# Start-up loading of the transposed input and its first high half, and the order of work on the SP, scalar and vector engines around the final output projection

A Trainium2 kernel in raw Bass, reviewed for correctness before it was run.

## The reference

~~~python
import jax, jax.numpy as jnp
from jax import lax
import numpy as np
D_MODEL = 1024
BATCH = 1
SEQ = 256
DEPTH = 2
EXPAND = 2
D_INNER = EXPAND * D_MODEL
POOL_WINDOWS = (2, 4, 8, 16)
N_POOL_GROUPS = len(POOL_WINDOWS)
POOL_GROUP_DIM = D_INNER // N_POOL_GROUPS
HEAD_DIM = 128
N_HEADS = D_INNER // HEAD_DIM
MOBA_BLOCK = 256
MOBA_TOPK = 3
Q_CHUNK = 16
ROPE_THETA = 10000.0
EPS = 1e-6
N_MIXERS = 2
kernel_name = "hybrid_pool_moba_gated"
def rms_norm(x, g):
    xf = x.astype(jnp.float32)
    y = xf * lax.rsqrt(jnp.mean(xf * xf, axis=-1, keepdims=True) + EPS)
    return (y * g.astype(jnp.float32)).astype(x.dtype)
def rope(x):
    S = x.shape[2]
    inv = ROPE_THETA ** (-jnp.arange(0, HEAD_DIM, 2, dtype=jnp.float32) / HEAD_DIM)
    ang = jnp.arange(S, dtype=jnp.float32)[:, None] * inv[None, :]
    cos, sin = jnp.cos(ang), jnp.sin(ang)
    xf = x.astype(jnp.float32)
    x1, x2 = xf[..., : HEAD_DIM // 2], xf[..., HEAD_DIM // 2:]
    out = jnp.concatenate([x1 * cos - x2 * sin, x2 * cos + x1 * sin], axis=-1)
    return out.astype(x.dtype)
def pool_mixer(u, w_pool, pool_scale):
    B, S, _ = u.shape
    uf = u.astype(jnp.float32).reshape(B, S, N_POOL_GROUPS, POOL_GROUP_DIM)
    cs = jnp.cumsum(uf, axis=1)
    pos = jnp.arange(1, S + 1, dtype=jnp.float32)
    outs = []
    for g, w in enumerate(POOL_WINDOWS):
        cg = cs[:, :, g]
        lag = jnp.pad(cg, ((0, 0), (w, 0), (0, 0)))[:, :S]
        cnt = jnp.minimum(pos, float(w))[None, :, None]
        outs.append((cg - lag) / cnt - uf[:, :, g])
    pooled = jnp.stack(outs, axis=2).astype(u.dtype)
    mixed = jnp.einsum('bsgc,gcd->bsgd', pooled, w_pool).reshape(B, S, D_INNER)
    return mixed * pool_scale
def pool_layer(x, norm_g, w_in, w_pool, pool_scale, w_out):
    h = rms_norm(x, norm_g)
    u, z = jnp.split(h @ w_in, 2, axis=-1)
    y = pool_mixer(u, w_pool, pool_scale) * jax.nn.silu(z)
    return x + y @ w_out
def moba_attention(q, k, v):
    B, H, S, dh = q.shape
    nb = -(-S // MOBA_BLOCK)
    pad = nb * MOBA_BLOCK - S
    kp = jnp.pad(k, ((0, 0), (0, 0), (0, pad), (0, 0)))
    vp = jnp.pad(v, ((0, 0), (0, 0), (0, pad), (0, 0)))
    kb = kp.reshape(B, H, nb, MOBA_BLOCK, dh)
    vb = vp.reshape(B, H, nb, MOBA_BLOCK, dh)
    k_mean = jnp.mean(kb.astype(jnp.float32), axis=3)
    q_blk = jnp.arange(S) // MOBA_BLOCK
    gate = jnp.einsum('bhsd,bhnd->bhsn', q.astype(jnp.float32), k_mean)
    past = jnp.arange(nb)[None, :] < q_blk[:, None]
    gate = jnp.where(past, gate, -jnp.inf)
    n_sel = min(MOBA_TOPK, nb)
    _, sel = lax.top_k(gate, n_sel)
    sel_valid = sel < q_blk[:, None]
    nc = S // Q_CHUNK
    def to_chunks(t):
        return jnp.moveaxis(t.reshape(B, H, nc, Q_CHUNK, *t.shape[3:]), 2, 0)
    scale = HEAD_DIM ** -0.5
    gather = jax.vmap(jax.vmap(lambda blocks, idx: blocks[idx]))
    def chunk_fn(args):
        c, qc, selc, validc = args
        start = c * Q_CHUNK
        own = start // MOBA_BLOCK
        k_own = lax.dynamic_slice_in_dim(kp, own * MOBA_BLOCK, MOBA_BLOCK, axis=2)
        v_own = lax.dynamic_slice_in_dim(vp, own * MOBA_BLOCK, MOBA_BLOCK, axis=2)
        q_pos = start + jnp.arange(Q_CHUNK)
        k_pos = own * MOBA_BLOCK + jnp.arange(MOBA_BLOCK)
        s_own = jnp.einsum('bhqd,bhkd->bhqk', qc, k_own).astype(jnp.float32) * scale
        s_own = jnp.where(k_pos[None, :] <= q_pos[:, None], s_own, -jnp.inf)
        k_sel = gather(kb, selc)
        v_sel = gather(vb, selc)
        s_sel = jnp.einsum('bhqd,bhqnkd->bhqnk', qc, k_sel).astype(jnp.float32) * scale
        s_sel = jnp.where(validc[..., None], s_sel, -jnp.inf)
        s = jnp.concatenate([s_own, s_sel.reshape(B, H, Q_CHUNK, n_sel * MOBA_BLOCK)], axis=-1)
        p = jax.nn.softmax(s, axis=-1).astype(v.dtype)
        p_own = p[..., :MOBA_BLOCK]
        p_sel = p[..., MOBA_BLOCK:].reshape(B, H, Q_CHUNK, n_sel, MOBA_BLOCK)
        return (jnp.einsum('bhqk,bhkd->bhqd', p_own, v_own)
                + jnp.einsum('bhqnk,bhqnkd->bhqd', p_sel, v_sel))
    out = lax.map(chunk_fn, (jnp.arange(nc), to_chunks(q), to_chunks(sel), to_chunks(sel_valid)))
    return jnp.moveaxis(out, 0, 2).reshape(B, H, S, dh)
def moba_layer(x, norm_g, w_in, q_norm, k_norm, w_out):
    B, S, _ = x.shape
    h = rms_norm(x, norm_g)
    q, k, v, z = jnp.split(h @ w_in, 4, axis=-1)
    def heads(t):
        return t.reshape(B, S, N_HEADS, HEAD_DIM).transpose(0, 2, 1, 3)
    q = rope(rms_norm(heads(q), q_norm))
    k = rope(rms_norm(heads(k), k_norm))
    v = heads(v)
    o = moba_attention(q, k, v).transpose(0, 2, 1, 3).reshape(B, S, D_INNER)
    return x + (o * jax.nn.silu(z)) @ w_out
def setup_inputs(seed: int = 0) -> dict:
    key = jax.random.key(seed)
    ks = jax.random.split(key, 12)
    f32 = jnp.float32
    nrm = jax.random.normal
    x = nrm(ks[0], (BATCH, SEQ, D_MODEL), f32)
    norm0 = 1.0 + 0.02 * nrm(ks[1], (D_MODEL,), f32)
    w_in0 = nrm(ks[2], (D_MODEL, 2 * D_INNER), f32) * D_MODEL ** -0.5
    w_pool0 = nrm(ks[3], (N_POOL_GROUPS, POOL_GROUP_DIM, POOL_GROUP_DIM), f32) * POOL_GROUP_DIM ** -0.5
    pool_scale0 = 1.0 + 0.02 * nrm(ks[4], (D_INNER,), f32)
    w_out0 = nrm(ks[5], (D_INNER, D_MODEL), f32) * D_INNER ** -0.5
    norm1 = 1.0 + 0.02 * nrm(ks[6], (D_MODEL,), f32)
    w_in1 = nrm(ks[7], (D_MODEL, 4 * D_INNER), f32) * D_MODEL ** -0.5
    q_norm1 = 1.0 + 0.02 * nrm(ks[8], (HEAD_DIM,), f32)
    k_norm1 = 1.0 + 0.02 * nrm(ks[9], (HEAD_DIM,), f32)
    w_out1 = nrm(ks[10], (D_INNER, D_MODEL), f32) * D_INNER ** -0.5
    return {"x": x,
            "norm0": norm0, "w_in0": w_in0, "w_pool0": w_pool0,
            "pool_scale0": pool_scale0, "w_out0": w_out0,
            "norm1": norm1, "w_in1": w_in1, "q_norm1": q_norm1,
            "k_norm1": k_norm1, "w_out1": w_out1}
def reference(x, norm0, w_in0, w_pool0, pool_scale0, w_out0,
              norm1, w_in1, q_norm1, k_norm1, w_out1):
    layers = (
        (pool_layer, (norm0, w_in0, w_pool0, pool_scale0, w_out0)),
        (moba_layer, (norm1, w_in1, q_norm1, k_norm1, w_out1)),
    )
    for i in range(DEPTH):
        layer_fn, params = layers[i]
        x = layer_fn(x, *params)
    return x
_drawn_inputs = setup_inputs
def setup_inputs(seed=0):
    import zlib
    import numpy as np
    out = dict(_drawn_inputs(seed))
    spreads = {}
    factors = {'norm0': 3.919, 'pool_scale0': 6.169, 'norm1': 8.0, 'q_norm1': 8.0, 'k_norm1': 8.0}
    for name, (base, spread) in spreads.items():
        noise = np.random.default_rng([zlib.crc32(name.encode()), seed]).standard_normal(out[name].shape)
        drawn = base * np.exp(spread * noise) if base else spread * noise
        out[name] = __import__('jax').numpy.asarray(drawn.astype(out[name].dtype))
    for name, factor in factors.items():
        out[name] = (out[name] * factor).astype(out[name].dtype)
    return out
~~~

## The kernel before

This version passed the check below.

Parts that the change does not touch are left out, as marked.

~~~python
from contextlib import ExitStack
import numpy as np
import concourse.bass as bass
from concourse import mybir
F32 = mybir.dt.float32
F32R = mybir.dt.float32r
ALU = mybir.AluOpType
ACT = mybir.ActivationFunctionType
AX_X = mybir.AxisListType.X
P = 128
Q = 32
MOVED = 16 * (P // Q)
SEQ = 256
D_MODEL = 1024
D_INNER = 2048
HEAD_DIM = 128
POOL_WINDOWS = (2, 4, 8, 16)
ROPE_THETA = 10000.0
EPS = 1e-6
TT = SEQ // P
KD = D_MODEL // P
KI = D_INNER // P
COLS = 512
GK = 4
GROUPS = D_INNER // COLS
HPG = COLS // HEAD_DIM
RING = 4
EDGE = max(POOL_WINDOWS)
PADDED = EDGE + SEQ
WARM_UP = 15
MASKED = -1e30
NO_MAX = -3.4e38
OUT0_ORDER = [(0, 0), (1, 0), (0, 1), (1, 1), (0, 2), (0, 3), (1, 2), (1, 3)]
LAYER0 = [(what, g, j) for g in range(GROUPS) for what in "uz" for j in range(2)]
LAYER0.insert(LAYER0.index(("z", 1, 0)), ("mix", 0, 0))
LAYER0 += [("mix", g, 0) for g in range(1, GROUPS)]
LAYER0 += [("out", half, q) for half, q in OUT0_ORDER]
GRANULE = {what: n for n, what in enumerate(LAYER0)}
LAST_OF = {(what, i): n for (what, i, _), n in GRANULE.items()}
PRODUCT = {what: i for i, what in enumerate(sorted(LAST_OF, key=LAST_OF.get))}
N_OUT0 = GRANULE["out", 0, 0]
N_L1 = len(LAYER0)
MIX_BANKS = (2, 0, 1, 3)
N_OUT1 = N_L1 + 8 * GROUPS
N_END = N_OUT1 + 8
OUT1_ORDER = [(0, 0), (0, 1), (1, 0), (1, 1), (0, 2), (1, 2), (0, 3), (1, 3)]
C_COS = 0
C_SIN = C_COS + TT * HEAD_DIM
C_END = C_SIN + TT * HEAD_DIM
# ... lines 50 to 73 left out
def bass_hybrid_trunk(nc, x, w_in0, w_pool0, w_out0, w_in1, w_out1, xT_in, gains_in, qk_gains, table, edge_table,
                      out):
    with ExitStack() as ctx:
        def sb(name, shape, dt=F32):
            return ctx.enter_context(nc.sbuf_tensor(name, shape, dt))
        def sem(name):
            return ctx.enter_context(nc.semaphore(name))
# ... lines 81 to 127 left out
        zeros = k_s[:, 1, COLS - P:]
        xT = wide[:, :, :].rearrange("p t n -> p (t n)")[:, 2 * D_MODEL:].rearrange("p (k s) -> p k s", k=KD)
        sqT = ysb[:, :, :, :].rearrange("p b t n -> p (b t n)")
        quarters = wide[:, :, :].rearrange("p t n -> p (t n)").rearrange("p (c t n) -> p c t n", c=4, t=TT)
# ... lines 132 to 137 left out
        staged = wide[:, :, :].rearrange("p t n -> p (t n)")
        gain_q = staged[:, C_END:C_END + HEAD_DIM]
        gain_k = staged[:, C_END + HEAD_DIM:C_END + 2 * HEAD_DIM]
        acc = [[ctx.enter_context(nc.psum_tensor(f"acc{b}{t}", [P, COLS], F32)) for t in range(TT)] for b in range(2)]
        aux = [ctx.enter_context(nc.psum_tensor(f"aux{i}", [P, COLS], F32)) for i in range(4)]
        banks = acc + [aux[0:2], aux[2:4]]
        zeros_made = sem("zeros_made")
        raw_landed = [sem(f"raw_landed{i}") for i in range(RING)]
        ident_made, gains_landed = sem("ident_made"), sem("gains_landed")
        edges_landed, table_landed = sem("edges_landed"), sem("table_landed")
        diag_made, rstd_spread, rstd_b_made = sem("diag_made"), sem("rstd_spread"), sem("rstd_b_made")
        pooled_made = sem("pooled_made")
        x_landed, xT_landed = sem("x_landed"), [sem(f"xT_landed{b}") for b in range(KD // 2)]
        piece_landed = [[sem(f"piece_landed{n}{k}") for k in range(GK - 1)] for n in range(2)]
        piece_hi, piece_split = sem("piece_hi"), sem("piece_split")
        h0_hi, h0_split = sem("h0_hi"), sem("h0_split")
        half_hi = [sem("half_hi0"), sem("half_hi1")]
        half_split = sem("half_split")
        hi_made = sem("hi_made")
        w_split = sem("w_split")
        w_used = sem("w_used")
        tile0_ready = sem("tile0_ready")
        tables_made, u_made = sem("tables_made"), sem("u_made")
        sqT_made, sqT_summed = sem("sqT_made"), sem("sqT_summed")
        sumT_made, mean_made = sem("sumT_made"), sem("mean_made")
        sumsq_made, rstd_made = sem("sumsq_made"), sem("rstd_made")
        h_turned, h_hi, h_split = sem("h_turned"), sem("h_hi"), sem("h_split")
        pooled_hi, pooled_split = sem("pooled_hi"), sem("pooled_split")
# ... lines 166 to 185 left out
        between = [nc.dram_tensor(f"between{i}", (P, TT * COLS), F32, kind="Internal").ap() for i in range(3 + GROUPS)]
        p_between = [nc.dram_tensor(f"p_between{h}", (P, 3 * P), F32, kind="Internal").ap() for h in range(HPG)]
# ... lines 188 to 206 left out
        def _(sp):
            def load(slot, src, n=None):
                if n is not None:
                    sp.wait_ge(w_split, n - RING + 1)
                sp.dma_start(raw[:, slot, :].rearrange("p (k n) -> p k n", k=GK), src).then_inc(raw_landed[slot], 16)
            def load_layer0(n):
# ... lines 213 to 245 left out
            for n in range(RING, N_L1):
                load_layer0(n)
                for g in range(GROUPS):
                    if n == LAST_OF["mix", g] + 7:
                        store_y0(g)
                    if n == LAST_OF["mix", g] + 8:
                        fetch_y0(g)
                        if g == 0:
                            sp.dma_start(xs[:, :, :], x[0].rearrange("(t p) n -> p t n", p=P)).then_inc(x_landed, 16)
            def store_q(g):
                sp.wait_ge(qk_blocked[0], g + 1)
# ... lines 257 to 269 left out
            def store_y1(g):
                sp.wait_ge(y1_blocked, g + 1)
                sp.wait_ge(y1T_landed, MOVED * g)
                store_blocks(between[2], y1_blocks, y1_stored)
            def fetch_y1(g):
                sp.wait_ge(y1_stored, 16 * (g + 1))
                fetch_blocks(y1_blocks, between[2], y1T_landed)
            def store_p(g, h):
                sp.wait_ge(p_blocked, HPG * g + h + 1)
                if g > 0:
                    sp.wait_ge(p_landed, MOVED * (HPG * (g - 1) + h + 1))
                store_blocks(p_between[h], p_blocks[:, h, :], p_stored)
            def fetch_p(g, h):
                sp.wait_ge(p_stored, 16 * (HPG * g + h + 1))
                fetch_blocks(p_blocks[:, h, :], p_between[h], p_landed, n=3 * Q)
            def moves(g, j):
                attend = 0 < g < GROUPS
                if (g, j) == (GROUPS, 0):
                    store_p(g - 1, 0)
                if j == 0 and g >= 2:
                    fetch_y1(g - 2)
                if (g, j) == (GROUPS, 0):
                    fetch_p(g - 1, 0)
                if j == 1 and attend:
                    store_p(g - 1, 0)
                if j == 2:
                    if attend:
                        fetch_p(g - 1, 0)
                        store_p(g - 1, 1)
                        fetch_p(g - 1, 1)
                    if g < GROUPS:
                        store_q(g)
                    if attend:
                        store_p(g - 1, 2)
                if j == 3:
                    if g < GROUPS:
                        fetch_q(g)
                    if attend:
                        fetch_p(g - 1, 2)
                        store_p(g - 1, 3)
                if j == 4 and attend:
                    fetch_p(g - 1, 3)
                if j == 5 and g < GROUPS:
                    store_k(g)
                if j == (6 if g < GROUPS - 1 else 5) and g < GROUPS:
                    fetch_k(g)
                if j == 7 and attend:
                    store_y1(g - 1)
            for i in range(8 * GROUPS + 8):
                if i >= 7:
                    moves(*divmod(i - 7, 8))
                if i < 8 * GROUPS:
                    g, j = divmod(i, 8)
                    src = w_in1_v[:, (j % 2) * GK:(j % 2 + 1) * GK, bass.ds((j // 2) * D_INNER + g * COLS, COLS)]
                    load(j % RING, src, N_L1 + 8 * g + j)
                else:
                    h, q = OUT1_ORDER[i - 8 * GROUPS]
                    load(i % RING, w_out1_v[:, q * GK:(q + 1) * GK, h * COLS:(h + 1) * COLS], N_L1 + i)
            last = GROUPS - 1
            for h in range(1, HPG):
                store_p(last, h)
                fetch_p(last, h)
            for i in range(2 * TT):
                h, t = i // TT, i % TT
                sp.wait_ge(out_made, i + 1)
                sp.dma_start(out[0, t * P:(t + 1) * P, h * COLS:(h + 1) * COLS],
                             ysb[:, h, t, :]).then_inc(out_stored, 16)
            sp.wait_ge(out_stored, 16 * 2 * TT)
        @block.gpsimd
        def _(pool):
            chain = Chain(pool, pool_chain)
            chain.done(pool.memset(ident[:, :], 0.0))
            pool.affine_select(out=ident[:, :], in_=ident[:, :], compare_op=ALU.not_equal, fill=1.0, base=0,
                               pattern=[[-1, P]], channel_multiplier=1).then_inc(ident_made, 1)
# ... lines 344 to 346 left out
            def row_norm():
                chain.done(pool.tensor_scalar(mean[:, :], mean[:, :], 1.0, EPS, ALU.mult, ALU.add))
                chain.done(pool.tensor_tensor(rstd[:, :], mean[:, :], minus_half[:, 0:TT], ALU.pow))
                pool.tensor_scalar(rstd_half[:, :], rstd[:, :], 0.5, 1.0, ALU.mult, ALU.mult).then_inc(rstd_made, 1)
            pool.wait_ge(raw_landed[2], 16)
            pool.tensor_scalar(w_hi[:, 2, 0:2 * COLS], raw[:, 2, 0:2 * COLS], 1.0, 1.0, ALU.mult,
                               ALU.mult).then_inc(half_hi[0], 1)
            pool.wait_ge(mean_made, 1)
            row_norm()
# ... lines 356 to 359 left out
            half = HEAD_DIM // 2
            chain.done(pool.tensor_scalar(gain_k, gain_k, HEAD_DIM ** 0.5, 1.0, ALU.mult, ALU.mult))
            for i, gain in enumerate((gain_q, gain_k)):
                for t in range(TT):
                    cos = staged[:, C_COS + t * HEAD_DIM:C_COS + (t + 1) * HEAD_DIM]
                    sin = staged[:, C_SIN + t * HEAD_DIM:C_SIN + (t + 1) * HEAD_DIM]
                    pool.tensor_tensor(rope_tab[:, 2 * i, t, :], cos, gain, ALU.mult)
                    pool.tensor_tensor(rope_tab[:, 2 * i + 1, t, 0:half], sin[:, 0:half], gain[:, half:], ALU.mult)
                    last = pool.tensor_tensor(rope_tab[:, 2 * i + 1, t, half:], sin[:, half:], gain[:, 0:half],
                                              ALU.mult)
            last.then_inc(tables_made, 1)
            pool.wait_ge(sumsq_made, 2 * TT)
            chain.done(pool.tensor_tensor(mean[:, :], sumsq[:, :, 0], sumsq[:, :, 1], ALU.add))
            chain.done(pool.tensor_scalar(mean[:, :], mean[:, :], 1.0 / D_MODEL, 1.0, ALU.mult, ALU.mult))
            row_norm()
            def norms(g, i):
                pool.wait_ge(squared[i], g + 1)
                if i == 0 and g >= 2:
                    pool.wait_ge(exp_made, HPG * (g - 1))
                ins = pool.tensor_tensor(q_rstd[:, g % 2] if i == 0 else k_rstd[:, :, :], qk_mean[:, i],
                                         minus_half[:, :].rearrange("p (t h) -> p t h", t=TT), ALU.pow)
                if i == 0:
                    chain.done(ins)
                    pool.tensor_scalar(minus_rstd[:, g % 2], q_rstd[:, g % 2], -1.0, 1.0, ALU.mult,
                                       ALU.mult).then_inc(qk_scaled, 1)
                else:
                    ins.then_inc(k_rstd_made, 1)
            for g in range(GROUPS):
                norms(g, 0)
                norms(g, 1)
        @block.scalar
        def _(act):
            act.dma_start(gains[:, :], gains_in).then_inc(gains_landed, 16)
            for b in range(KD // 2):
                act.dma_start(xT[:, 2 * b:2 * b + 2, :], xT_in[:, 2 * b:2 * b + 2, :]).then_inc(xT_landed[b], 16)
            act.wait_ge(pool_chain, 2)
            act.activation(row_sum[:, 0, 0:1], minus_half[:, 0:1], ACT.Exp)
            def weight_hi(n, slot, landed):
                act.wait_ge(raw_landed[slot], landed)
                act.wait_ge(w_used, n - RING + 1)
                act.activation(w_hi[:, slot, :], raw[:, slot, :], ACT.Copy).then_inc(hi_made, 1)
            def static_hi(n):
                weight_hi(n, n % RING, 16 * (n // RING + 1))
            def turned_hi(dst, f0, bank, turned, made, gain=None):
                act.wait_ge(turned[0], turned[1])
                if gain is None:
                    act.activation(dst[:, bass.ds(f0, 2), :].rearrange("p f s -> p (f s)"), aux[bank][:, :],
                                   ACT.Copy).then_inc(made, 1)
                    return
                for j in range(2):
                    ins = act.activation(dst[:, f0 + j, :], aux[bank][:, j * SEQ:(j + 1) * SEQ], ACT.Copy,
                                         scale=gains[:, gain + f0 + j:gain + f0 + j + 1])
                ins.then_inc(made, 1)
            def squares(t, half):
                act.activation(ysb[:, half, t], xs[:, t, half * COLS:(half + 1) * COLS], ACT.Square,
                               accum_out=sumsq[:, t, half:half + 1]).then_inc(sumsq_made, 1)
            act.wait_ge(gains_landed, 16)
            for i in range(KD):
                n, k = i // GK, i % GK
                if i % 2 == 0:
                    act.wait_ge(xT_landed[i // 2], 16)
                act.activation(hT_hi[:, i, :], xT[:, i, :], ACT.Copy, scale=gains[:, i:i + 1]).then_inc(h0_hi, 1)
                act.wait_ge((*piece_landed[n], raw_landed[n])[k], 16)
                piece = slice(k * COLS, (k + 1) * COLS)
                act.activation(w_hi[:, n, piece], raw[:, n, piece], ACT.Copy).then_inc(piece_hi, 1)
            act.wait_ge(raw_landed[2], 16)
            act.activation(w_hi[:, 2, 2 * COLS:], raw[:, 2, 2 * COLS:], ACT.Copy).then_inc(half_hi[1], 1)
            for b in range(KD // 2):
                act.activation(sqT[:, 2 * b * SEQ:2 * (b + 1) * SEQ],
                               xT[:, 2 * b:2 * b + 2, :].rearrange("p k s -> p (k s)"),
                               ACT.Square).then_inc(sqT_made, 1)
            act.wait_ge(raw_landed[3], 16)
            act.activation(w_hi[:, 3, :], raw[:, 3, :], ACT.Copy).then_inc(hi_made, 1)
            def mean_squares():
                act.wait_ge(sumT_made, 1)
                act.activation(mean[:, :], aux[3][:, 0:TT], ACT.Copy, scale=1.0 / D_MODEL).then_inc(mean_made, 1)
            def pooled_out(g):
                act.wait_ge(pooled_made, g + 1)
                act.activation(aT_hi[:, HPG * g:HPG * (g + 1), :], pooled, ACT.Copy).then_inc(pooled_hi, 1)
            def layer0(g):
                if g == 0:
                    mean_squares()
                static_hi(GRANULE["u", g, 0] + 4)
                if g == 0:
                    act.wait_ge(rstd_spread, 1)
                    act.activation(rstd_b[:, :], aux[2][:, 0:SEQ], ACT.Copy).then_inc(rstd_b_made, 1)
                static_hi(GRANULE["u", g, 0] + 5)
                for n in range(GRANULE["u", g, 1] + 5, GRANULE["z", g, 1] + 4):
                    static_hi(n)
                    if n == GRANULE["u", g, 1] + 5:
                        pooled_out(g)
                if g == 0:
                    act.wait_ge(tables_made, 1)
                for t in range(TT):
                    layer0_ready(act, t, "z", g)
                    act.activation(quarters[:, g, t, :], acc[1][t][:, :], ACT.Tanh,
                                   scale=rstd_half[:, t:t + 1]).then_inc(tanh_made, 1)
                static_hi(GRANULE["z", g, 1] + 4)
            for g in range(GROUPS):
                layer0(g)
# ... lines 460 to 482 left out
            static_hi(N_L1 + 2)
            def exp_scores(g, h):
                act.wait_ge(bias_made, HPG * g + h + 1)
                if HPG * g + h > 0:
# ... lines 487 to 489 left out
                act.activation(probs[:, P:3 * P], aux[h % 2][:, P:3 * P], ACT.Exp, bias=exp_bias[:, h, 1:2],
                               scale=q_rstd[:, g % 2, 1, h:h + 1], accum_out=row_sum[:, h, 1:2]).then_inc(exp_made, 1)
            def probs_out(g, h):
                act.wait_ge(p_landed, MOVED * (HPG * g + h + 1))
                if HPG * g + h > 0:
                    act.wait_ge(o_ready, HPG * g + h)
                act.activation(probsT[:, :].rearrange("p (n a i) -> p n a i", n=3, i=Q),
                               p_blocks[:, h, :].rearrange("p (a n i) -> p n a i", n=3, i=Q),
                               ACT.Copy).then_inc(pT_made, 1)
            def qkv_evacuate(g, which, first=False):
                if first:
# ... lines 501 to 530 left out
            def tanh_z(g, first):
                for t in range(TT):
# ... lines 533 to 535 left out
                    act.activation(gate1[:, t, :], acc[1][t][:, :], ACT.Tanh,
                                   scale=rstd_half[:, t:t + 1]).then_inc(tanh_made, 1)
            def lay_q(g):
                act.wait_ge(qkT_landed[0], MOVED * (g + 1))
# ... lines 540 to 542 left out
                for t in range(TT):
                    act.activation(qT[:, :, t * P:(t + 1) * P].rearrange("p h (a i) -> p h a i", i=Q), moved[:, t], ACT.Copy).then_inc(qT_made, 1)
            def y1_hi(g):
                act.wait_ge(y1T_landed, MOVED * (g + 1))
                for t in range(TT):
                    act.activation(y_tiles(aT_hi, g, t), y1T[:, :, t].rearrange("p a h i -> p h a i"),
                                   ACT.Copy).then_inc(y_hi, 1)
            def y1_hi_last():
                for b in range(2):
                    turned_hi(aT_hi, HPG * last + 2 * b, b, (y_turned, b + 1), y_hi)
            def layer1(g, attend):
# ... lines 554 to 560 left out
                if attend:
                    exp_scores(g - 1, 1)
                qk_squares(g, 0)
                w(2)
                if attend:
                    exp_scores(g - 1, 2)
                    probs_out(g - 1, 0)
                w(3)
                qkv_evacuate(g, 1, not attend)
                if attend:
                    exp_scores(g - 1, 3)
                    probs_out(g - 1, 1)
                qk_squares(g, 1)
                w(4)
                scale_k(g)
                if attend:
                    probs_out(g - 1, 2)
                w(5)
                if g >= 2:
                    y1_hi(g - 2)
                if attend:
                    probs_out(g - 1, 3)
                w(6)
                lay_q(g)
                qkv_evacuate(g, 2, not attend)
                w(7)
                tanh_z(g, not attend)
            h1_hi(1)
            act.wait_ge(rstd_made, 2)
            layer1(0, attend=False)
            for g in range(1, GROUPS):
                layer1(g, attend=True)
            last = GROUPS - 1
            exp_scores(last, 0)
            for j in range(5):
                static_hi(N_OUT1 + 3 + j)
                if j + 1 < HPG:
                    exp_scores(last, j + 1)
                if j == 2:
                    y1_hi(last - 1)
                if j >= 2:
                    probs_out(last, j - 2)
            probs_out(last, 3)
            y1_hi_last()
        @block.tensor
        def _(pe):
            def granule(n, slot, buf, free, src_hi, src_lo, k0, first, last, need=None, mid=None, mid_at=2,
                        halves=False):
                if first and free:
                    pe.wait_ge(*free)
                if halves:
                    pe.wait_ge(half_split, 1)
                else:
                    pe.wait_ge(w_split, n + 1)
                order = [(t, k) for t in range(TT) for k in range(GK)] if last and not mid and not need else \
                    [(t, k) for k in range(GK) for t in range(TT)]
                for i, (t, k) in enumerate(order):
                    if mid and i == mid_at * TT:
                        mid()
                    if halves and i == GK // 2 * TT:
                        pe.wait_ge(w_split, n + 1)
                    if need and t == 0:
                        need(k0 + k)
                    whi = w_hi[:, slot, k * COLS:(k + 1) * COLS]
                    wlo = w_lo[:, slot, k * COLS:(k + 1) * COLS]
                    shi = src_hi[:, k0 + k, t * P:(t + 1) * P]
                    slo = src_lo[:, k0 + k, t * P:(t + 1) * P]
                    a = banks[buf][t][:, :]
                    pe.matmul(a, shi, whi, start=first and k == 0, stop=False)
                    pe.matmul(a, shi, wlo, start=False, stop=False)
                    ins = pe.matmul(a, slo, whi, start=False, stop=last and k == GK - 1)
                    if last and k == GK - 1 and t == 0:
                        ins.then_inc(tile0_ready, 1)
                    if i == TT * GK - 1:
                        ins.then_inc(w_used, 1)
            def u_tile(f):
                return acc[0][f // 2][:, (f % 2) * SEQ:(f % 2 + 1) * SEQ]
            def early_granule(n):
                for k, i, f in [(k, i, f) for k in range(GK) for i in range(3) for f in range(HPG)]:
                    if f == 0 and i == 0:
                        pe.wait_ge(h0_hi, GK * n + k + 1)
                        pe.wait_ge(piece_hi, GK * n + k + 1)
                    if f == 0 and i == 1:
                        pe.wait_ge(*((piece_split, (GK - 1) * n + k + 1) if k < GK - 1 else (w_split, n + 1)))
                    if f == 0 and i == 2:
                        pe.wait_ge(h0_split, GK * n + k + 1)
                    src, w = (hT_lo if i == 2 else hT_hi), (w_lo if i == 1 else w_hi)
                    c = k * COLS + f * P
                    ins = pe.matmul(u_tile(f), w[:, n, c:c + P], src[:, GK * n + k, :],
                                    start=(n, i, k, f % 2) == (0, 0, 0, 0), stop=(n, i, k) == (1, 2, GK - 1),
                                    skip_group_check=True)
                    if n == 1 and i == 2 and k == GK - 1 and f == 1:
                        ins.then_inc(tile0_ready, 1)
                ins.then_inc(w_used, 1)
            def u_granule(g, j):
# ... lines 656 to 659 left out
                for f in range(HPG):
                    for k in range(GK):
                        c = k * COLS + f * P
                        whi, wlo = w_hi[:, n % RING, c:c + P], w_lo[:, n % RING, c:c + P]
                        shi, slo = hT_hi[:, GK * j + k, :], hT_lo[:, GK * j + k, :]
                        end = j == 1 and k == GK - 1
                        pe.matmul(u_tile(f), wlo, shi, start=j == 0 and k == 0 and f % 2 == 0, stop=False,
                                  skip_group_check=True)
                        pe.matmul(u_tile(f), whi, shi, start=False, stop=False, skip_group_check=True)
                        ins = pe.matmul(u_tile(f), whi, slo, start=False, stop=end, skip_group_check=True)
                        if end and f == 1:
                            ins.then_inc(tile0_ready, 1)
                ins.then_inc(w_used, 1)
# ... lines 673 to 776 left out
            def y_needed(k):
                if k % 2 == 0:
                    pe.wait_ge(y_split, 8 + (k // 2 + 1 if k >= HPG * last else 2 * (k // HPG) + 2))
            for j, (half, q) in enumerate(OUT1_ORDER):
                inside = {6: lambda: turn_y1_last(1), 7: None}.get(j, lambda: attend(last, j + 1))
                granule(N_OUT1 + j, j % RING, half, ((qkv_out[2], TT * GROUPS), (gate_made, 2 * TT * GROUPS))[half],
                        aT_hi, aT_lo, GK * q, first=q == 0, last=q == 3, need=y_needed if j < 7 else None,
                        mid=inside, mid_at=0 if j == 6 else 3)
                if j == 4:
                    turn_y1_last(0)
        @block.vector
        def _(dve):
            chain = Chain(dve, dve_chain)
            dve.memset(zeros, 0.0).then_inc(zeros_made, 1)
            def weight_lo(n, slot):
                dve.wait_ge(hi_made, n - RING + 2)
                dve.tensor_tensor(w_lo[:, slot, :], raw[:, slot, :], w_hi[:, slot, :].bitcast(F32),
                                  ALU.subtract).then_inc(w_split, 1)
            def turned_lo(dst, hi_src, f0, bank, hi_sem, hi_count, made, gain=None):
# ... lines 796 to 801 left out
                for j in range(2):
                    ins = dve.scalar_tensor_tensor(dst[:, f0 + j, :], aux[bank][:, j * SEQ:(j + 1) * SEQ],
                                                   gains[:, gain + f0 + j:gain + f0 + j + 1],
                                                   hi_src[:, f0 + j, :].bitcast(F32), ALU.mult, ALU.subtract)
                ins.then_inc(made, 1)
            def part_lo(n, a, b, made):
                part = slice(a * COLS, b * COLS)
                return dve.tensor_tensor(w_lo[:, n, part], raw[:, n, part], w_hi[:, n, part].bitcast(F32),
                                         ALU.subtract).then_inc(made, 1)
            def piece_lo(n, k):
                dve.wait_ge(piece_hi, GK * n + k + 1)
                part_lo(n, k, k + 1, piece_split if k < GK - 1 else w_split)
            for i in range(KD):
                piece_lo(i // GK, i % GK)
                dve.wait_ge(h0_hi, i + 1)
                dve.scalar_tensor_tensor(hT_lo[:, i, :], xT[:, i, :], gains[:, i:i + 1],
                                         hT_hi[:, i, :].bitcast(F32), ALU.mult, ALU.subtract).then_inc(h0_split, 1)
            dve.wait_ge(half_hi[0], 1)
            part_lo(2, 0, 2, half_split)
            dve.wait_ge(half_hi[1], 1)
            part_lo(2, 2, 4, w_split)
            dve.wait_ge(sqT_made, KD // 2)
            width = KD * SEQ
            while width > SEQ:
                width //= 2
                ins = dve.tensor_tensor(sqT[:, 0:width], sqT[:, 0:width], sqT[:, width:2 * width], ALU.add)
                if width > SEQ:
# ... lines 829 to 831 left out
            def u_out(g):
                for t in range(TT):
                    layer0_ready(dve, t, "u", g)
                    if t == 0:
                        dve.wait_ge(*((pooled_made, g) if g else (rstd_b_made, 1)))
                    dve.tensor_tensor(uT[:, 2 * t:2 * t + 2, EDGE:], acc[0][t][:, :].rearrange("p (f s) -> p f s", f=2),
                                      rstd_b[:, :].unsqueeze(1).to_broadcast([P, 2, SEQ]), ALU.mult).then_inc(u_made, 1)
            def pooled_out(g):
                dve.wait_ge(u_made, TT * (g + 1))
# ... lines 841 to 848 left out
                chain.done(dve.tensor_tensor(win[:, :, EDGE:2 * EDGE], win[:, :, EDGE:2 * EDGE],
                                             edges[:, g, :].unsqueeze(1).to_broadcast([P, HPG, EDGE]), ALU.mult))
                if g > 0:
                    dve.wait_ge(pooled_split, g)
                dve.scalar_tensor_tensor(pooled, sums[g % 2][:, :, EDGE:], 1.0 / POOL_WINDOWS[g], uT[:, :, EDGE:],
                                         ALU.mult, ALU.subtract).then_inc(pooled_made, 1)
            def pooled_rest(g):
                dve.wait_ge(pooled_hi, g + 1)
# ... lines 857 to 922 left out
            def x1(half):
                dve.wait_ge(x_landed, 16)
                for t in range(TT):
                    layer0_ready(dve, t, "out", half)
# ... lines 927 to 941 left out
            x1(1)
            def head_max(g, h):
                dve.wait_ge(qk_scaled, g + 1)
                dve.wait_ge(scores_ready, HPG * g + h + 1)
# ... lines 946 to 950 left out
                dve.tensor_tensor(exp_bias[:, h, :], row_max[:, h, :], minus_rstd[:, g % 2, :, h],
                                  ALU.mult).then_inc(bias_made, 1)
            def head_out(g, h):
                dve.wait_ge(exp_made, HPG * g + h + 1)
                chain.done(dve.reciprocal(row_inv[:, h, :], row_sum[:, h, :]))
# ... lines 956 to 964 left out
            half = HEAD_DIM // 2
            def turn_probs(g, h):
                dve.wait_ge(exp_made, HPG * g + h + 1)
                if g > 0:
# ... lines 969 to 996 left out
            def gate_z(g):
                for t in range(TT):
# ... lines 999 to 1001 left out
                    ins.then_inc(gate_made, 1)
            def y1_lo_bank(g, b):
                turned_lo(aT_lo, aT_hi, HPG * g + 2 * b, b, y_hi, 8 + 2 * g + b + 1, y_split)
            def y1_lo(g):
                for t in range(TT):
                    dve.wait_ge(y_hi, 8 + 2 * g + t + 1)
                    dve.tensor_tensor(y_tiles(aT_lo, g, t), y1T[:, :, t].rearrange("p a h i -> p h a i"),
                                      y_tiles(aT_hi, g, t).bitcast(F32), ALU.subtract).then_inc(y_split, 1)
            def layer1(g, attend):
# ... lines 1011 to 1018 left out
                if attend:
                    head_max(g - 1, 1)
                    turn_probs(g - 1, 1)
                    dve.wait_ge(gate_made, TT * (GROUPS + g))
                rope(g, 0, (lambda: head_max(g - 1, 2)) if attend else None)
                if attend:
                    turn_probs(g - 1, 2)
                w(2)
                if attend:
                    head_max(g - 1, 3)
                    head_out(g - 1, 0)
                    turn_probs(g - 1, 3)
                w(3)
                if attend:
                    head_out(g - 1, 1)
                w(4)
                rope(g, 1)
                if attend:
                    head_out(g - 1, 2)
                w(5)
                if attend:
                    head_out(g - 1, 3)
                w(6)
                if g >= 2:
                    y1_lo(g - 2)
                if attend:
                    y1_turn(g - 1)
                w(7)
                gate_z(g)
            h1_lo(1)
            dve.wait_ge(tables_made, 1)
            layer1(0, attend=False)
            for g in range(1, GROUPS):
                layer1(g, attend=True)
            last = GROUPS - 1
            head_max(last, 0)
            dve.wait_ge(gate_made, TT * 2 * GROUPS)
            for j in range(6):
                if j < HPG:
                    turn_probs(last, j)
                n = N_OUT1 + 3 + j
                if n < N_END:
                    weight_lo(n, n % RING)
                if j + 1 < HPG:
                    head_max(last, j + 1)
                if j == 5:
                    y1_lo_bank(last, 0)
                if j == 2:
                    y1_lo(last - 1)
                if j >= 2:
                    head_out(last, j - 2)
            y1_lo_bank(last, 1)
            for half in range(2):
                for t in range(TT):
                    product_ready(dve, t, 30 + half, N_OUT1 + 6 + half)
                    dve.wait_ge(y_turned, 2)
                    dve.tensor_tensor(ysb[:, half, t, :], acc[half][t][:, :], xs[:, t, half * COLS:(half + 1) * COLS],
                                      ALU.add).then_inc(out_made, 1)
_INS = ["x", "w_in0", "w_pool0", "w_out0", "w_in1", "w_out1"]
def kernel(**inputs):
    import concourse.bacc as _bacc
    from concourse import mybir as _mybir
    from concourse.bass_utils import run_bass_kernel_spmd as _run
    nc = _bacc.Bacc("TRN2", target_bir_lowering=False, num_devices=1)
    arrays, args = {}, []
    table, edge_table = constant_tables()
    xT_in = np.ascontiguousarray(np.asarray(inputs["x"])[0].reshape(SEQ, KD, P).transpose(2, 1, 0))
    gains_in = np.concatenate([np.asarray(inputs[n]) for n in ("norm0", "norm1", "pool_scale0")]).reshape(-1, P)
    gains_in = np.ascontiguousarray(gains_in.T)
    qk_gains = np.concatenate([np.asarray(inputs[n]) for n in ("q_norm1", "k_norm1")])
    laid_out = [(n, np.ascontiguousarray(inputs[n])) for n in _INS]
    laid_out += [("xT", xT_in), ("gains", gains_in), ("qk_gains", qk_gains), ("table", table),
                 ("edge_table", edge_table)]
    for name, a in laid_out:
        arrays[f"in_{name}_dram"] = a
        args.append(nc.dram_tensor(f"in_{name}_dram", a.shape, _mybir.dt.from_np(a.dtype), kind="ExternalInput").ap())
    args.append(nc.dram_tensor("out_0_dram", (1, SEQ, D_MODEL), F32, kind="ExternalOutput").ap())
# ... lines 1096 to 1099 left out
~~~

## The change

The change shortens both ends of the kernel. At the start, the transposed input arrives in five pieces (`X_PIECES`) with a small first one, and the vector engine makes the first slice of `hT_hi` so that the scalar engine can go straight to the first weight piece. At the end, the last group's probability stores and fetches are interleaved with the last two weight loads. The scalar and vector tails are written out by hand, so that score, softmax and transpose work of the last four heads overlaps better with the output granules.

~~~diff
--- before.py
+++ after.py
@@ -24,8 +24,9 @@
 GK = 4
 GROUPS = D_INNER // COLS
 HPG = COLS // HEAD_DIM
 RING = 4
+X_PIECES = [(0, 1), (1, 2), (2, 4), (4, 6), (6, 8)]
 EDGE = max(POOL_WINDOWS)
 PADDED = EDGE + SEQ
 WARM_UP = 15
 MASKED = -1e30
@@ -146,12 +147,12 @@
         ident_made, gains_landed = sem("ident_made"), sem("gains_landed")
         edges_landed, table_landed = sem("edges_landed"), sem("table_landed")
         diag_made, rstd_spread, rstd_b_made = sem("diag_made"), sem("rstd_spread"), sem("rstd_b_made")
         pooled_made = sem("pooled_made")
-        x_landed, xT_landed = sem("x_landed"), [sem(f"xT_landed{b}") for b in range(KD // 2)]
+        x_landed, xT_landed = sem("x_landed"), [sem(f"xT_landed{b}") for b in range(len(X_PIECES))]
         piece_landed = [[sem(f"piece_landed{n}{k}") for k in range(GK - 1)] for n in range(2)]
         piece_hi, piece_split = sem("piece_hi"), sem("piece_split")
-        h0_hi, h0_split = sem("h0_hi"), sem("h0_split")
+        first_h0_hi, h0_hi, h0_split = sem("first_h0_hi"), sem("h0_hi"), sem("h0_split")
         half_hi = [sem("half_hi0"), sem("half_hi1")]
         half_split = sem("half_split")
         hi_made = sem("hi_made")
         w_split = sem("w_split")
@@ -283,14 +284,10 @@
                 sp.wait_ge(p_stored, 16 * (HPG * g + h + 1))
                 fetch_blocks(p_blocks[:, h, :], p_between[h], p_landed, n=3 * Q)
             def moves(g, j):
                 attend = 0 < g < GROUPS
-                if (g, j) == (GROUPS, 0):
-                    store_p(g - 1, 0)
                 if j == 0 and g >= 2:
                     fetch_y1(g - 2)
-                if (g, j) == (GROUPS, 0):
-                    fetch_p(g - 1, 0)
                 if j == 1 and attend:
                     store_p(g - 1, 0)
                 if j == 2:
                     if attend:
@@ -314,22 +311,33 @@
                 if j == (6 if g < GROUPS - 1 else 5) and g < GROUPS:
                     fetch_k(g)
                 if j == 7 and attend:
                     store_y1(g - 1)
-            for i in range(8 * GROUPS + 8):
-                if i >= 7:
-                    moves(*divmod(i - 7, 8))
+            def load_layer1(i):
                 if i < 8 * GROUPS:
                     g, j = divmod(i, 8)
                     src = w_in1_v[:, (j % 2) * GK:(j % 2 + 1) * GK, bass.ds((j // 2) * D_INNER + g * COLS, COLS)]
                     load(j % RING, src, N_L1 + 8 * g + j)
                 else:
                     h, q = OUT1_ORDER[i - 8 * GROUPS]
                     load(i % RING, w_out1_v[:, q * GK:(q + 1) * GK, h * COLS:(h + 1) * COLS], N_L1 + i)
-            last = GROUPS - 1
-            for h in range(1, HPG):
-                store_p(last, h)
-                fetch_p(last, h)
+            last, end = GROUPS - 1, 8 * GROUPS + 8
+            for i in range(end - 2):
+                if i >= 7:
+                    moves(*divmod(i - 7, 8))
+                load_layer1(i)
+            moves(last, 7)
+            store_p(last, 0)
+            fetch_y1(last - 1)
+            store_p(last, 1)
+            fetch_p(last, 0)
+            load_layer1(end - 2)
+            fetch_p(last, 1)
+            store_p(last, 2)
+            load_layer1(end - 1)
+            fetch_p(last, 2)
+            store_p(last, 3)
+            fetch_p(last, 3)
             for i in range(2 * TT):
                 h, t = i // TT, i % TT
                 sp.wait_ge(out_made, i + 1)
                 sp.dma_start(out[0, t * P:(t + 1) * P, h * COLS:(h + 1) * COLS],
@@ -388,11 +396,12 @@
                 norms(g, 0)
                 norms(g, 1)
         @block.scalar
         def _(act):
-            act.dma_start(gains[:, :], gains_in).then_inc(gains_landed, 16)
-            for b in range(KD // 2):
-                act.dma_start(xT[:, 2 * b:2 * b + 2, :], xT_in[:, 2 * b:2 * b + 2, :]).then_inc(xT_landed[b], 16)
+            for b, (k0, k1) in enumerate(X_PIECES):
+                act.dma_start(xT[:, k0:k1, :], xT_in[:, k0:k1, :]).then_inc(xT_landed[b], 16)
+                if b == 0:
+                    act.dma_start(gains[:, :], gains_in).then_inc(gains_landed, 16)
             act.wait_ge(pool_chain, 2)
             act.activation(row_sum[:, 0, 0:1], minus_half[:, 0:1], ACT.Exp)
             def weight_hi(n, slot, landed):
                 act.wait_ge(raw_landed[slot], landed)
@@ -415,16 +424,19 @@
                                accum_out=sumsq[:, t, half:half + 1]).then_inc(sumsq_made, 1)
             act.wait_ge(gains_landed, 16)
             for i in range(KD):
                 n, k = i // GK, i % GK
-                if i % 2 == 0:
-                    act.wait_ge(xT_landed[i // 2], 16)
-                act.activation(hT_hi[:, i, :], xT[:, i, :], ACT.Copy, scale=gains[:, i:i + 1]).then_inc(h0_hi, 1)
+                if i > 0:
+                    for b, (k0, _) in enumerate(X_PIECES):
+                        if k0 == i:
+                            act.wait_ge(xT_landed[b], 16)
+                    act.activation(hT_hi[:, i, :], xT[:, i, :], ACT.Copy, scale=gains[:, i:i + 1]).then_inc(h0_hi, 1)
                 act.wait_ge((*piece_landed[n], raw_landed[n])[k], 16)
                 piece = slice(k * COLS, (k + 1) * COLS)
                 act.activation(w_hi[:, n, piece], raw[:, n, piece], ACT.Copy).then_inc(piece_hi, 1)
             act.wait_ge(raw_landed[2], 16)
             act.activation(w_hi[:, 2, 2 * COLS:], raw[:, 2, 2 * COLS:], ACT.Copy).then_inc(half_hi[1], 1)
+            act.wait_ge(xT_landed[0], 16)
             for b in range(KD // 2):
                 act.activation(sqT[:, 2 * b * SEQ:2 * (b + 1) * SEQ],
                                xT[:, 2 * b:2 * b + 2, :].rearrange("p k s -> p (k s)"),
                                ACT.Square).then_inc(sqT_made, 1)
@@ -590,17 +602,21 @@
             layer1(0, attend=False)
             for g in range(1, GROUPS):
                 layer1(g, attend=True)
             last = GROUPS - 1
+            static_hi(N_OUT1 + 3)
             exp_scores(last, 0)
-            for j in range(5):
-                static_hi(N_OUT1 + 3 + j)
-                if j + 1 < HPG:
-                    exp_scores(last, j + 1)
-                if j == 2:
-                    y1_hi(last - 1)
-                if j >= 2:
-                    probs_out(last, j - 2)
+            exp_scores(last, 1)
+            static_hi(N_OUT1 + 4)
+            exp_scores(last, 2)
+            static_hi(N_OUT1 + 5)
+            probs_out(last, 0)
+            exp_scores(last, 3)
+            y1_hi(last - 1)
+            probs_out(last, 1)
+            static_hi(N_OUT1 + 6)
+            static_hi(N_OUT1 + 7)
+            probs_out(last, 2)
             probs_out(last, 3)
             y1_hi_last()
         @block.tensor
         def _(pe):
@@ -637,9 +653,9 @@
                 return acc[0][f // 2][:, (f % 2) * SEQ:(f % 2 + 1) * SEQ]
             def early_granule(n):
                 for k, i, f in [(k, i, f) for k in range(GK) for i in range(3) for f in range(HPG)]:
                     if f == 0 and i == 0:
-                        pe.wait_ge(h0_hi, GK * n + k + 1)
+                        pe.wait_ge(*((h0_hi, GK * n + k) if n or k else (first_h0_hi, 1)))
                         pe.wait_ge(piece_hi, GK * n + k + 1)
                     if f == 0 and i == 1:
                         pe.wait_ge(*((piece_split, (GK - 1) * n + k + 1) if k < GK - 1 else (w_split, n + 1)))
                     if f == 0 and i == 2:
@@ -810,11 +826,14 @@
                                          ALU.subtract).then_inc(made, 1)
             def piece_lo(n, k):
                 dve.wait_ge(piece_hi, GK * n + k + 1)
                 part_lo(n, k, k + 1, piece_split if k < GK - 1 else w_split)
+            dve.wait_ge(gains_landed, 16)
+            dve.wait_ge(xT_landed[0], 16)
+            dve.tensor_scalar(hT_hi[:, 0, :], xT[:, 0, :], gains[:, 0:1], 1.0, ALU.mult, ALU.mult).then_inc(first_h0_hi, 1)
             for i in range(KD):
                 piece_lo(i // GK, i % GK)
-                dve.wait_ge(h0_hi, i + 1)
+                dve.wait_ge(*((h0_hi, i) if i else (first_h0_hi, 1)))
                 dve.scalar_tensor_tensor(hT_lo[:, i, :], xT[:, i, :], gains[:, i:i + 1],
                                          hT_hi[:, i, :].bitcast(F32), ALU.mult, ALU.subtract).then_inc(h0_split, 1)
             dve.wait_ge(half_hi[0], 1)
             part_lo(2, 0, 2, half_split)
@@ -1050,24 +1069,30 @@
             layer1(0, attend=False)
             for g in range(1, GROUPS):
                 layer1(g, attend=True)
             last = GROUPS - 1
+            def w(j):
+                weight_lo(N_OUT1 + j, (N_OUT1 + j) % RING)
             head_max(last, 0)
+            head_max(last, 1)
+            turn_probs(last, 0)
+            w(3)
+            turn_probs(last, 1)
+            w(4)
+            head_max(last, 2)
+            turn_probs(last, 2)
+            w(5)
+            head_max(last, 3)
             dve.wait_ge(gate_made, TT * 2 * GROUPS)
-            for j in range(6):
-                if j < HPG:
-                    turn_probs(last, j)
-                n = N_OUT1 + 3 + j
-                if n < N_END:
-                    weight_lo(n, n % RING)
-                if j + 1 < HPG:
-                    head_max(last, j + 1)
-                if j == 5:
-                    y1_lo_bank(last, 0)
-                if j == 2:
-                    y1_lo(last - 1)
-                if j >= 2:
-                    head_out(last, j - 2)
+            head_out(last, 0)
+            turn_probs(last, 3)
+            y1_lo(last - 1)
+            head_out(last, 1)
+            w(6)
+            w(7)
+            head_out(last, 2)
+            y1_lo_bank(last, 0)
+            head_out(last, 3)
             y1_lo_bank(last, 1)
             for half in range(2):
                 for t in range(TT):
                     product_ready(dve, t, 30 + half, N_OUT1 + 6 + half)
~~~

## The check

The check is the build for the chip, then a run in the instruction-level simulator with its race detector on. The run must end, and the outputs must be finite and agree with the reference within bounds. The ways it can end:

A. it passes
B. a data race: two accesses to the same memory (SBUF, PSUM or DRAM) that nothing orders, a PSUM bank conflict among them
C. a semaphore race: a wait that different increments can meet, or an increment or clear that is not ordered with a wait and can change what the wait sees
D. deadlock or hang: instructions wait on each other for ever, whether the build finds the cycle, the simulator stops, or the run times out
E. NaN or inf turns up in an output or on the way
F. wrong values: finite, but they differ from the reference by more than the check allows
G. a read of memory that was never written or still holds another tile's data, or an access out of bounds
H. the build refuses the kernel: no space, an operand or instruction that the hardware rules do not allow, or a check of the builder such as low-precision accumulation
I. the chip stops the program with an error

## The review, before the run

**Start-up, `hT_hi` slice 0.** The vector engine writes it after `dve.wait_ge(gains_landed, 16)` and `dve.wait_ge(xT_landed[0], 16)`. The PE reads it after `(first_h0_hi, 1)`, and `hT_lo[:, 0]` waits on the same semaphore. The scalar engine now adds to `h0_hi` only for i = 1..7, so slice i is ready at value i. `(h0_hi, GK * n + k)` and `(h0_hi, i)` match that.

**Start-up, `xT`.** Pieces begin at 0, 1, 2, 4, 6. Scalar waits for pieces 1 to 4 fall at i = 1, 2, 4, 6. The squares read all of `xT`, and piece 0 is covered by the new `act.wait_ge(xT_landed[0], 16)`. Vector reads of slices 1..7 inherit the landing through `h0_hi`. Every piece has its own semaphore.

**Numerics.** The first slice is `x * gain * 1.0`, written to the same tile. Other vector and pool instructions already write the hi/lo matmul operands. No shape changes.

**Weights in the tail.** `N_L1` is 28, so slots still agree with `n % RING`. The old loop covered `N_OUT1+3..7`. The new calls do the same on both engines: five `static_hi` and `w(3)`..`w(7)`, in order.

**Deadlock, walked in order.** This assumes `attend(last, n)` makes scores n and output n-3, which fits the six calls.
- `head_max(last, 1)` needs scores from granule `N_OUT1`, whose weights were split in `layer1(3)`. It does not need `turn_probs(last, 0)`.
- `exp_scores(last, 1)` needs `turn_probs(last, 0)`, which needs `exp_scores(last, 0)`.
- `static_hi(N_OUT1+5)` needs `w_used >= N_OUT1+2`. Granules 0 and 1 carry only scores 1 and 2, so they finish.
- `probs_out(last, 0)` needs `fetch_p(last, 0)`. That fetch now sits behind `store_p(last, 1)`, so it needs `turn_probs(last, 1)`, which comes earlier on the vector engine.
- Load 38 needs the split of `N_OUT1+2`. Load 39 needs `w(3)` and, through `store_p(last, 2)`, `turn_probs(last, 2)`. Neither needs load 39.
- Granule 4 needs `y1_lo(last - 1)`, behind `head_out(last, 0)` and `turn_probs(last, 3)`. These need granule 2's output and scores 3. No cycle.
- `y1_lo_bank(last, 0)` still comes before `head_out(last, 3)`, as before.

**Reused buffers.** `head_max(last, 1)` rewrites `exp_bias[:, 1]`. The scalar read for the previous group was covered by `turn_probs(2, 3)` waiting for `exp_made` 12. `head_out` before `y1_lo(g-2)` already happens in `layer1`, so that order is not new. The later `gate_made` wait still precedes `head_out(last, 0)`. In `layer1`, `turn_probs` also ran before that wait. The score banks `aux[0]` and `aux[1]` alternate, so scalar and vector reads of neighbouring heads stay on different banks; for one head, `exp_scores` waits for `bias_made`.

**Least trusted: `p_stored` and `p_landed` in the SP tail.** Stores and fetches used to alternate strictly. Now `store_p(last, 0)` and `store_p(last, 1)` can both be outstanding when `fetch_p(last, 0)` waits for 16·13 = 208. `fetch_p(last, 1)` waits for 224, but its store was issued before `fetch_p(last, 0)`. Eight fetch DMAs can therefore be outstanding while the scalar engine waits for 64·13 = 832.

The Trainium skill's DMA page says that two DMAs in flight on one semaphore can satisfy a wait with mixed engine increments. On silicon this is weaker than the old order.

For the check, all these DMAs are issued from one queue, with equal sizes per kind. The passing version already let `fetch_p(g-1, 1)` be issued with no wait on `p_landed` for head 0. It relied on same-queue order through the store of head 1. If the detector orders increments within a queue, the new waits are unambiguous: 208 is store 0 and 832 is fetch 0. Data hazards on `p_between[h]` and `p_blocks[:, h, :]` are separate per head and keep their explicit waits.

Two more semaphores should fit.

Chances: A 0.62, B 0.05, C 0.20, D 0.06, E 0.01, F 0.03, G 0.01, H 0.02, I 0.00.

Forecast: A

## The result

The version failed with a semaphore race.

~~~text
SemaphoreRace: SP (I-409) waits for semaphore $181 p_stored >= 208, which can be met by SP (I-399) (incremented it to 208) and also by SP (I-407) (incremented it to 224): on hardware the wait may pass after either.
~~~

## The repair

A later version passed the same check. Against the failing version:

~~~diff
--- before.py
+++ after.py
@@ -173,19 +173,20 @@
         summed = [sem("q_summed"), sem("k_summed")]
         squared = [sem("q_squared"), sem("k_squared")]
         qk_scaled = sem("qk_scaled")
         k_rstd_made, k_scaled = sem("k_rstd_made"), sem("k_scaled")
         qk_blocked = [sem("q_blocked"), sem("k_blocked")]
         qT_made = sem("qT_made")
         qkT_landed = [sem("qT_landed"), sem("kT_landed")]
         y1_blocked, y1T_landed = sem("y1_blocked"), sem("y1T_landed")
         qk_stored, y1_stored = [sem("q_stored"), sem("k_stored")], sem("y1_stored")
-        p_blocked, p_stored, p_landed = sem("p_blocked"), sem("p_stored"), sem("p_landed")
+        p_blocked = sem("p_blocked")
+        p_stored, p_landed = ([sem(f"{n}{h}") for h in range(HPG)] for n in ("p_stored", "p_landed"))
         scores_ready, bias_made, exp_made = sem("scores_ready"), sem("bias_made"), sem("exp_made")
         pT_made, o_ready, y1_made = sem("pT_made"), sem("o_ready"), sem("y1_made")
         out_made, out_stored = sem("out_made"), sem("out_stored")
         dve_chain, pool_chain = sem("dve_chain"), sem("pool_chain")
         between = [nc.dram_tensor(f"between{i}", (P, TT * COLS), F32, kind="Internal").ap() for i in range(3 + GROUPS)]
         p_between = [nc.dram_tensor(f"p_between{h}", (P, 3 * P), F32, kind="Internal").ap() for h in range(HPG)]
         block = ctx.enter_context(nc.Block())
         y0_blocks = [buf.rearrange("p a b -> p (a b)")[:, 0:TT * COLS] for buf in
                      (xs[:, :, :], qkT[:, 0], qkT[:, 1], ysb[:, 0])]
@@ -272,23 +273,23 @@
                 sp.wait_ge(y1_blocked, g + 1)
                 sp.wait_ge(y1T_landed, MOVED * g)
                 store_blocks(between[2], y1_blocks, y1_stored)
             def fetch_y1(g):
                 sp.wait_ge(y1_stored, 16 * (g + 1))
                 fetch_blocks(y1_blocks, between[2], y1T_landed)
             def store_p(g, h):
                 sp.wait_ge(p_blocked, HPG * g + h + 1)
                 if g > 0:
-                    sp.wait_ge(p_landed, MOVED * (HPG * (g - 1) + h + 1))
-                store_blocks(p_between[h], p_blocks[:, h, :], p_stored)
+                    sp.wait_ge(p_landed[h], MOVED * g)
+                store_blocks(p_between[h], p_blocks[:, h, :], p_stored[h])
             def fetch_p(g, h):
-                sp.wait_ge(p_stored, 16 * (HPG * g + h + 1))
-                fetch_blocks(p_blocks[:, h, :], p_between[h], p_landed, n=3 * Q)
+                sp.wait_ge(p_stored[h], 16 * (g + 1))
+                fetch_blocks(p_blocks[:, h, :], p_between[h], p_landed[h], n=3 * Q)
             def moves(g, j):
                 attend = 0 < g < GROUPS
                 if j == 0 and g >= 2:
                     fetch_y1(g - 2)
                 if j == 1 and attend:
                     store_p(g - 1, 0)
                 if j == 2:
                     if attend:
                         fetch_p(g - 1, 0)
@@ -496,19 +497,19 @@
             def exp_scores(g, h):
                 act.wait_ge(bias_made, HPG * g + h + 1)
                 if HPG * g + h > 0:
                     act.wait_ge(p_blocked, HPG * g + h)
                 act.activation(probs[:, 0:P], aux[h % 2][:, 0:P], ACT.Exp, bias=exp_bias[:, h, 0:1],
                                scale=q_rstd[:, g % 2, 0, h:h + 1], accum_out=row_sum[:, h, 0:1])
                 act.activation(probs[:, P:3 * P], aux[h % 2][:, P:3 * P], ACT.Exp, bias=exp_bias[:, h, 1:2],
                                scale=q_rstd[:, g % 2, 1, h:h + 1], accum_out=row_sum[:, h, 1:2]).then_inc(exp_made, 1)
             def probs_out(g, h):
-                act.wait_ge(p_landed, MOVED * (HPG * g + h + 1))
+                act.wait_ge(p_landed[h], MOVED * (g + 1))
                 if HPG * g + h > 0:
                     act.wait_ge(o_ready, HPG * g + h)
                 act.activation(probsT[:, :].rearrange("p (n a i) -> p n a i", n=3, i=Q),
                                p_blocks[:, h, :].rearrange("p (a n i) -> p n a i", n=3, i=Q),
                                ACT.Copy).then_inc(pT_made, 1)
             def qkv_evacuate(g, which, first=False):
                 if first:
                     pass
                 elif which < 2:
~~~

## Why

**The fault.** The new SP tail issues its DMAs in this order:

`store_p(last, 0)`, `fetch_y1(last - 1)`, `store_p(last, 1)`, `fetch_p(last, 0)`

Every probability store adds to the one semaphore `p_stored`, and every fetch waits on it with `sp.wait_ge(p_stored, 16 * (HPG * g + h + 1))`.

**The arithmetic.** `last` is 3 and `HPG` is 4. Groups 0 to 2 make 12 stores, which bring the count to 192. `store_p(last, 0)` brings it to 208 and `store_p(last, 1)` to 224. `fetch_p(last, 0)` waits for 16·(4·3 + 0 + 1) = 208.

These are the numbers in the message. The wait is I-409, the increment to 208 is I-399 and the increment to 224 is I-407.

**Why nothing orders the two.** Only a wait that has seen store 0 complete could hold back store 1. `store_p(last, 1)` waits for `p_blocked` 14 and for `p_landed` at 64·(4·2 + 1 + 1) = 640, which concerns the previous group. `fetch_y1(last - 1)` waits on `y1_stored`. None of these observes `p_stored` at 208. Both stores can therefore be in flight when the SP engine reaches the wait, and increments of either can make up the count. The message shows that issue from one engine did not count as an order.

**Why the earlier version passed.** There, store and fetch alternated. In `moves`, each `fetch_p` waits for its own store before the next `store_p` is issued. The old tail did the same, with head 0 at `(GROUPS, 0)` and then the loop `store_p(last, h)`, `fetch_p(last, h)`. At most one store was outstanding on `p_stored`.

**The repair.** The lines that remove the reported race give each head its own `p_stored[h]`: the declaration, `store_blocks(..., p_stored[h])` and `sp.wait_ge(p_stored[h], 16 * (g + 1))`. The fetch of head 0 now waits for 64 on a semaphore that the store of head 1 never touches.

Stores of one head in successive groups stay ordered. `store_p(g, h)` waits for `p_landed[h]` at `MOVED * g`, and that earlier fetch began only after the earlier store's wait. This is a cure. The wait now means that this particular store has landed.

The same change to `p_landed` does not bear on the reported message. It does separate the fetches of heads 0 and 1. In the failing tail nothing before `fetch_p(last, 1)` waits for the fetch of head 0. Both could be adding to `p_landed` while the scalar engine waits for 832 in `probs_out(last, 0)`. Putting `p_blocked` on a line of its own changes nothing.

The repair leaves the start-up pieces, `first_h0_hi` and the order of calls in the rewritten scalar and vector tails as they were, and that version passed. They have no part in the failure.

**What is not settled.** The check reported one race, so whether `p_landed` would have been reported next is unknown. The passing version also issued `fetch_p(g - 1, 1)` without waiting for head 0's fetch, and no report came. In that version the fetch of head 1 waited for a store that was issued after the fetch of head 0. In the failing tail that store comes earlier. Whether this link matters to the checker is not shown. No run is shown of splitting `p_stored` alone, or of moving `store_p(last, 1)` back behind `fetch_p(last, 0)`.

## On a chip

It could do harm. The Trainium skill's DMA page (DMA: Bandwidth & Descriptors) says that a wait on a semaphore shared by two DMAs in flight can pass before the first has fully landed, and reports stale data seen on trn2. By the code, `fetch_p(last, 0)` could then read part of `p_between[0]` as the previous group left it, giving wrong probabilities with no error; no chip run is shown.

## The review in hindsight

The review named the right place and the right numbers: two stores outstanding on `p_stored` while `fetch_p(last, 0)` waits for 208. It even cited the rule that such a wait can be met by mixed increments. It still chose A and gave C 0.20.

The step that went wrong is "If the detector orders increments within a queue, the new waits are unambiguous". The forecast rested on order within one queue, although the page just cited says that the up to 16 engines of a DMA finish independently and that completion is not first-in first-out per issuing engine.

The support offered was a precedent: "The passing version already let `fetch_p(g-1, 1)` be issued with no wait on `p_landed` for head 0". That concerns `p_landed`. For `p_stored` the old code had no such case, as the sequence `fetch_p(g - 1, 0)`, `store_p(g - 1, 1)`, `fetch_p(g - 1, 1)` in `moves` shows. The change was the first to put two stores in flight on that semaphore.

"Data hazards on `p_between[h]` … keep their explicit waits" leaned on the very wait that had become ambiguous.

The walk that found no deadlock and the checks of the start-up came to the right conclusion, as the repaired version passed with the start-up and the order of calls in the tails unchanged.

## What to carry to other kernels

When DMAs are reordered for overlap, list for each semaphore which DMAs can be in flight at each wait. If a second DMA on the same semaphore can be issued before a wait has observed the first, or a DMA that the same engine issued after the first, a cumulative count short of what both add no longer names one DMA, and issue from the same engine does not by itself help. Give each buffer in flight its own semaphore, or keep store and wait strictly alternating, and in either case, where a wait takes less than all that the DMAs in flight add, check that a wait has seen the previous DMA on that semaphore, or one that the same engine issued after it (both spread over all 16 DMA engines), complete before the next one is issued. A tolerated case on one semaphore does not show that another is safe.
